# A change to a kernel

A Trainium2 kernel in raw Bass. Each change is traced through the code before it is run; then its result is given, and at the end why.

## The inputs

From the reference program:

~~~python
D_MODEL = 1024
BATCH = 1
SEQ = 512
DEPTH = 1
D_MIX = D_MODEL
HEAD_DIM = 64
ATTN_WIDTH = D_MIX // 2
CONV_WIDTH = D_MIX - ATTN_WIDTH
N_HEADS = ATTN_WIDTH // HEAD_DIM
N_KV_HEADS = 2
GQA_GROUP = N_HEADS // N_KV_HEADS
KV_WIDTH = N_KV_HEADS * HEAD_DIM
N_CONV_GROUPS = CONV_WIDTH // HEAD_DIM
WINDOW = 128
CONV_K = 3
IN_WIDTH = ATTN_WIDTH + 2 * KV_WIDTH + 3 * CONV_WIDTH
N_KEYS = 128
N_EXPERTS = N_KEYS * N_KEYS
PEER_HEADS = 8
PEER_TOPK = 16
D_KEY = 256
D_HALF = D_KEY // 2
PEER_CHUNK = 128
EPS = 1e-6
NEG = -1e30
DEPTH_2 = 2
N_MIXERS = 2
MLA_HEADS = 8
MLA_Q_LORA = 256
MLA_KV_LORA = 256
MLA_NOPE = 128
MLA_ROPE = 64
MLA_V = 128
ROPE_THETA = 10000.0
Q_BLOCK = 128
HGRN_HEADS = 8
HGRN_DK = D_MODEL // HGRN_HEADS
HGRN_DV = D_MODEL // HGRN_HEADS
HGRN_CHUNK = 64
D_FF = ((8 * D_MODEL // 3 + 255) // 256) * 256
D_PLE = 256
LN_EPS = 1e-5
RMS_EPS = 1e-6
DEEPNORM_ALPHA = (2 * DEPTH_2) ** 0.25
DEEPNORM_BETA = (8 * DEPTH_2) ** -0.25
_drawn_inputs = setup_inputs
def setup_inputs(seed=0):
    out = dict(first_inputs(seed))
    for name, value in second_inputs(seed + 1).items():
        if name != "x":
            out[name + "_2"] = value
    return out
def setup_inputs(seed=0):
    import zlib
    import numpy as np
    out = dict(_drawn_inputs(seed))
    spreads = {}
    factors = {'norm1_g': 3.454,
     'b_in': 3.007,
     'attn_sinks': 8.0,
     'attn_out_g': 5.021,
     'conv_out_g': 5.349,
     'b_out': 4.044,
     'norm2_g': 4.016,
     'final_g': 3.237,
     'mla_q_norm_2': 8.0,
     'mla_kv_norm_2': 8.0,
     'hgrn_lb_logits_2': 8.0,
     'hgrn_out_norm_2': 5.839}
    for name, (base, spread) in spreads.items():
        noise = np.random.default_rng([zlib.crc32(name.encode()), seed]).standard_normal(out[name].shape)
        drawn = base * np.exp(spread * noise) if base else spread * noise
        out[name] = __import__('jax').numpy.asarray(drawn.astype(out[name].dtype))
    for name, factor in factors.items():
        out[name] = (out[name] * factor).astype(out[name].dtype)
    return out
~~~

## The kernel

This version passes the check below. Parts that the changes do not touch are left out, as marked.

~~~python
import numpy as np
import concourse.bass as bass
from concourse import mybir
from contextlib import ExitStack
F32 = mybir.dt.float32
F32R = mybir.dt.float32r
U32 = mybir.dt.uint32
I32 = mybir.dt.int32
ALU = mybir.AluOpType
ACT = mybir.ActivationFunctionType
AX = mybir.AxisListType.X
PLANES = 74
P = 128
T = 512
D = 1024
KC = D // P
TB = T // P
RING = 4
SPLIT = 2
BLOCKS = 8
HEADS = 8
# ... lines 22 to 28 left out
FF = 22
ALPHA = (2 * 2) ** 0.25
NEG = -1e30
LOWEST = -3e38
CH = 64
# ... lines 34 to 40 stand in the diff
    PARTS += [(f"ffn_in{_i}", 2 * FF), (f"ffn_down{_i}", 24), (f"ple_proj{_i}", 2), (f"ple_gate{_i}", 8)]
FIRST = {}
NTILES = 0
for _name, _n in PARTS:
# ... lines 45 to 51 stand in the diff
_p = 0
# ... lines 53 to 71 stand in the diff
_n0 = 0
for _name, _n in SPLITS:
    SPL[_name] = _n0
# ... lines 75 to 81 stand in the diff
        ("attn_out_g", 4), ("conv_out_g", 4), ("b_out", 8), ("norm2_g", 8), ("final_g", 8), ("q_norm", 2),
        ("kv_norm", 2), ("lb", 16), ("out_norm", 8), ("ln_mix_g", 16), ("ln_mix_b", 16), ("ln_ffn_g", 16),
        ("ln_ffn_b", 16), ("inv_freq", 1), ("sin_sign", 1)]
# ... lines 85 to 92 left out
def build(nc, stream, ada_w, x_in, params, positions, ple_in, out, gate_map, gelu_map):
    with ExitStack() as ctx:
# ... lines 95 to 98 left out
        ps = ctx.enter_context(nc.psum_tensor("ps", [P, 8, T], F32))
        ring = [sb(f"ring{i}", [P, BLOCKS, P]) for i in range(RING)]
        whi = [sb(f"whi{i}", [P, BLOCKS, P], F32R) for i in range(SPLIT)]
        wlo = [sb(f"wlo{i}", [P, BLOCKS, P], F32R) for i in range(SPLIT)]
        X = sb("X", [P, KC, T])
# ... lines 104 to 107 left out
        parts = {name: [overlay(f"{name}_{side}", first, n, F32R) for side, first in zip(("hi", "lo"), PARTS_AT[name])]
# ... lines 109 to 125 left out
        eps = sb("eps", [P, 2])
# ... lines 127 to 135 left out
        hi_ready = sem("hi_ready")
        lo_ready = sem("lo_ready")
        tiles_started = sem("tiles_started")
        product_ready = sem("product_ready")
        bank_free = sem("bank_free")
# ... lines 141 to 156 left out
        rstd_spread = sem("rstd_spread")
        scaled_ready = sem("scaled_ready")
# ... lines 159 to 173 left out
        o_taken = sem("o_taken")
# ... lines 175 to 194 left out
        rope_ready = sem("rope_ready")
# ... lines 196 to 224 left out
        def col(name, j=0, n=1):
            return par[:, COL[name] + j:COL[name] + j + n]
        def plane(i):
            return A[:, i, :]
# ... lines 229 to 240 left out
        ADA_FIRST, ADA_RING, ADA_ROWS = 24, 0, (56, 58)
        ADA_BANKS = ((7, 1), (6, 5))
        def ada_group(g):
            first = ADA_FIRST + 8 * g if g < 4 else ADA_RING + 8 * ((g - 4) % 3)
# ... lines 245 to 258 left out
        gate_ring = A[:, GR:GR + 8, :].rearrange("p (h x) t -> p h (x t)", h=2)\
            .rearrange("p h (b n) -> p h b n", b=TB)
        accf = A[:, 64:72, :].rearrange("p a t -> p (a t)")
        staging = A[:, STAGE:STAGE + 32, :].rearrange("p a t -> p (a t)").rearrange("p (i t) -> p i t", i=NKEY)
        turned = accf[:, 2048:2048 + 4 * P].rearrange("p (a t) -> p a t", a=4)
# ... lines 264 to 270 stand in the diff
        FORGET, VALUE, OUT_GATE, QUERY = range(4)
        SLOTS = 8
        def two(first, h):
            return plane(first + h % 2)
        def out_gate(h):
            return plane((HGT, HGT + 1, HVF + 1)[h % 3])
        def states(h, c):
            first = HSTATE + 2 * (h % 2) + c // 4
            return A[:, first, c % 4 * P:c % 4 * P + P]
        def hi(name, j):
            return parts[name][0][:, j, :]
        def lo(name, j):
            return parts[name][1][:, j, :]
        NORM = {}
        NORM.update(norm1=(68, 72), heads=(68, 16), norm2=(68, 72), final=(68, 72),
                    cq=(68, 72), ckv=(68, 73), mix0=(68, 72), ffn0=(68, 72), mix1=(68, 72),
                    ffn1=(68, 72))
        AFTER = {"mix0": "mla", "ffn0": "ffn0", "mix1": "hgrn", "ffn1": "ffn1"}
        eps_col = {1e-6: eps[:, 0:1], 1e-5: eps[:, 1:2]}
        def sm(unit, c, n=1):
            return small[:, 64 + 16 * (unit % 2) + c:64 + 16 * (unit % 2) + c + n]
        LN = {"mix0": 0, "ffn0": 1, "mix1": 2, "ffn1": 3}
# ... lines 293 to 308 stand in the diff
            mm = nc.tensor.matmul
            def tile_in(tile, i=0):
                pe.wait_ge(split_ready, i + tile + 1)
                return whi[tile % SPLIT], wlo[tile % SPLIT]
            def three(out_, left, right, start, stop):
                (lh, ll), (rh, rl) = left, right
                first = mm(out_, lh, rh, start=start, stop=False)
                mm(out_, lh, rl, start=False, stop=False)
                return first, mm(out_, ll, rh, start=False, stop=stop)
            def unsplit(name, ready, operand, k0=0, k1=KC):
                t, p = FIRST[name], PROD[name]
                for k in range(k0, k1):
                    if k == 0:
                        tile_in(t)
                        pe.wait_ge(bank_free, p + 1)
                    ready(k)
# ... lines 325 to 331 stand in the diff
                    pe.wait_ge(lo_ready, SPL[operand] + k + 1)
# ... lines 333 to 338 stand in the diff
                            begun.then_inc(tiles_started, 1)
                        if k == kb - 1:
                            last.then_inc(product_ready, 1)
            def linear(name, operand, kb=8, tiles=None, first=0, count=None, mean_of=None, begun=False,
                       fill=lambda: None, ready=None, whole=lambda k: X[:, k, :]):
                t0 = FIRST[tiles or name]
                p0 = p_first = PROD[name] + first
                pad = 8 * -(-kb // 8) if kb > 8 else kb
# ... lines 347 to 359 stand in the diff
                                tile_in(t0 + s, i * body)
                            wh, wl = (x[(t0 + s) % SPLIT][:, w, :] for x in (whi, wlo))
                            if p == p_first + released:
                                pe.wait_ge(lo_ready, SPL[operand] + b + 1)
                            begun, last = three(ps[:, p % 2, :], (wh, wl), (hi(operand, b), lo(operand, b)), b == 0,
                                                b == kb - 1)
                            if w == 0:
                                begun.then_inc(tiles_started, 1)
                        last.then_inc(product_ready, 1)
                loops = n // per
                if mean_of:
                    def mean(j, i=0):
                        pe.wait_ge(residual_ready, i * per + RES[mean_of] + j + 1)
# ... lines 373 to 386 left out
                elif loops > 1:
                    if name in RELEASED:
                        some(t0, p0, 0, per, released=True)
                    with pe.Fori(int(name in RELEASED), loops) as i:
                        some(t0, p0, i, per)
# ... lines 392 to 398 stand in the diff
            def sums(name):
                k = SUMMED[name]
                g = NUMBER[name]
                if g >= 2:
                    pe.wait_ge(root_ready, g - 1)
                for j in range(k):
                    c = NSQ[name] + j
                    pe.wait_ge(sq_ready, c + 1)
                    out_, left = ps[:, 2 + g % 2, :], ones[:]
                    if name in PACKED:
                        out_, left = ps[0:32, 2 + g % 2, :], PACKED[name][:, 28 - 4 * j:60 - 4 * j]
                    mm(out_, left, plane(NORM[name][0] + c % 4), start=j == 0, stop=j == k - 1).then_inc(sq_used, 1)
            def spread(name):
                pe.wait_ge(rstd_ready, NUMBER[name] + 1)
                for j in range(SUMMED[name]):
                    if j >= 2:
                        pe.wait_ge(scaled_ready, SCALED[name] + j - 1)
                    mm(ps[:, 4 + j % 2, :], spread_halves[:, j, :], A[0:32, NORM[name][1], :], start=True, stop=True)\
                        .then_inc(spread_ready, 1)
            def spread_rstd(name):
                pe.wait_ge(rstd_ready, NUMBER[name] + 1)
                for tb in range(TB):
                    row = slice(32 * tb, 32 * tb + 1)
                    mm(blocked_rstd(name)[:, tb, :], ones[row, :], A[row, NORM[name][1], 0:P], start=True, stop=True)\
                        .then_inc(rstd_spread, 1)
            def ada_sum(g):
                part = g // 2
                tiles, loaded, value = ada_group(g)
# ... lines 427 to 456 left out
            def win_scores(u):
# ... lines 458 to 460 left out
                lo = P if n == 0 else 0
# ... lines 462 to 535 left out
            def up_step(t, i, s, k):
# ... lines 537 to 540 left out
                wh, wl = (x[(FIRST["up"] + t + s) % SPLIT][:, k, :] for x in (whi, wlo))
                begun, last = three(ps[:, p % 2, :], (wh, wl), (hi("norm2", k), lo("norm2", k)), k == 0, k == KC - 1)
# ... lines 543 to 546 left out
            def expert_up(first, n):
                def pair(i):
# ... lines 549 to 557 left out
            for tb in range(TB):
# ... lines 559 to 567 left out
                with pe.Fori(0, AMONG[tb] // 2) as i:
                    for s in range(2):
                        for k in range(KC):
                            up_step(done, i, s, k)
                            for m in range(toks // KC):
                                at = s * toks + k * toks // KC + m
# ... lines 574 to 582 left out
            pe.wait_ge(bank_free, 2 + PROD["up"] + NKEY)
            pe.wait_ge(gate_bank_free, 2 + P)
            pe.wait_ge(route_taken, TB)
            def expert_down(n0, i=0):
                for s in range(4):
                    n = n0 + s
                    t = FIRST["down"] + n
                    wh, wl = tile_in(t, i * 4)
                    pe.wait_ge(mixed_lo, i * 4 + n + 1)
                    for d in range(8):
                        begun, last = three(ps[:, d, :], (wh[:, d, :], wl[:, d, :]), (hi("mixed", s), lo("mixed", s)),
                                            n == 0, n == NKEY - 1)
                        if d == 0:
                            begun.then_inc(tiles_started, 1)
# ... lines 597 to 601 left out
            expert_down(NKEY - 4)
            pe.wait_ge(residual_ready, RES["peer"] + 4)
            pe.wait_ge(sums_ready, KC)
# ... lines 605 to 621 stand in the diff
                    out_ = ps[:, 2 + g, 0:(n + 1) * P]
                    mm(out_, A[:, QN + h, n * P:(n + 1) * P], A[:, KN + h, 0:(n + 1) * P], start=True, stop=False)
                    r = slice(64 * g, 64 * g + 64)
# ... lines 625 to 636 stand in the diff
                for g in range(2):
                    for kb in range(n + 1):
# ... lines 639 to 644 stand in the diff
                    for kb in range(n + 1):
# ... lines 646 to 652 stand in the diff
                for q in range(q0, q1):
                    p, t = PROD[f"ple_proj{i}"] + q, FIRST[f"ple_proj{i}"] + q // 4
                    if q % 4 == 0:
                        tile_in(t)
                    pe.wait_ge(bank_free, p + 1)
                    for b in range(2):
                        wh, wl = (x[t % SPLIT][:, q % 4 * 2 + b, :] for x in (whi, wlo))
                        if q == 0:
                            pe.wait_ge(lo_ready, SPL[f"p{i}"] + b + 1)
                        begun, last = three(ps[:, p % 2, :], (wh, wl), (hi(f"p{i}", b), lo(f"p{i}", b)), b == 0, b == 1)
                        if q % 4 == 0 and b == 0:
                            begun.then_inc(tiles_started, 1)
                    last.then_inc(product_ready, 1)
            def ffn_and_ple(i):
                spread_rstd(f"mix{i}")
                linear(f"ffn_in{i}", f"mix{i}", ready=lambda k: pe.wait_ge(h_ready, KC * LN[f"mix{i}"] + k + 1))
# ... lines 669 to 675 left out
                linear(f"ple_gate{i}", f"ffn{i}", ready=lambda k: pe.wait_ge(h_ready, KC * LN[f"ffn{i}"] + k + 1))
            ffn_and_ple(0)
            def hgrn_part(h, part, k0, k1):
                t, p = FIRST["hgrn"] + 4 * h + part, PROD["hgrn"] + 4 * h + part
                for k in range(k0, k1):
                    if k == 0:
                        tile_in(t)
                        pe.wait_ge(bank_free, p + 1)
                    if h == 0 and part == VALUE:
                        pe.wait_ge(lo_ready, SPL["x_hgrn"] + k + 1)
                    wh, wl = (x[t % SPLIT][:, k, :] for x in (whi, wlo))
                    begun, last = three(ps[:, p % 2, :], (wh, wl), (hi("x_hgrn", k), lo("x_hgrn", k)), k == 0,
# ... lines 688 to 734 left out
            def hgrn_o_part(q, k0, k1):
                t, p = FIRST["hgrn_o"] + q, PROD["hgrn_o"] + q
                for k in range(k0, k1):
# ... lines 738 to 741 left out
                    wh, wl = (x[t % SPLIT][:, k, :] for x in (whi, wlo))
                    begun, last = three(ps[:, p % 2, :], (wh, wl), (hi("o_hgrn", k), lo("o_hgrn", k)), k == 0,
# ... lines 744 to 753 left out
            for i in range(HEADS + 2):
                a, b, c = i, i - 1, i - 2
                for s in range(SLOTS):
# ... lines 757 to 776 left out
                    if 0 <= b < HEADS:
# ... lines 778 to 782 left out
                        if s == 1:
                            pe.wait_ge(bank_free, 2 + PROD["hgrn"] + 4 * b + VALUE + 1)
# ... lines 785 to 797 left out
        def _(act):
            fn = nc.scalar.activation
            def take(name, j, out_, func=ACT.Copy, **kw):
                p = PROD[name] + j
# ... lines 802 to 807 stand in the diff
                for j in range(k):
                    c = NSQ[name] + j
                    if c >= 4:
# ... lines 811 to 816 stand in the diff
                        rows = slice(32 * tb, 32 * tb + 32)
                        last = fn(A[rows, NORM[name][1], 0:P], ps[rows, 2 + g % 2, tb * P:(tb + 1) * P], ACT.Sqrt,
                                  scale=1.0 / width, bias=eps_col[eps][rows])
                    last.then_inc(root_ready, 1)
                else:
                    rows = slice(0, 32 if name in PACKED else P)
                    fn(A[rows, NORM[name][1], :], ps[rows, 2 + g % 2, :], ACT.Sqrt, scale=1.0 / width,
                       bias=eps_col[eps][rows]).then_inc(root_ready, 1)
            def high(name, src, ready, func=ACT.Copy, **kw):
                for j in range(dict(SPLITS)[name]):
                    ready(j)
                    fn(hi(name, j), src(j), func, **{k: x(j) for k, x in kw.items()}).then_inc(hi_ready, 1)
# ... lines 829 to 834 left out
            act.sem_inc(bank_free, 2)
            act.sem_inc(gate_bank_free, 2)
            act.wait_ge(params_loaded, 16)
            fn(cs[:], col("c", 0, 8), ACT.Silu).then_inc(silu_ready, 1)
# ... lines 839 to 846 left out
            high("norm1", lambda j: plane(TMPH + j), lambda j: act.wait_ge(scaled_ready, SCALED["norm1"] + j + 1),
# ... lines 848 to 851 left out
            def attention(base, n_units, exps, turned_out, o_out, extra=lambda u: None, first=lambda: None):
                for u in range(n_units):
                    if u == 0:
                        exps(0)
                        first()
                    b = base + u
                    act.wait_ge(pt_ready, b + 1)
                    if b - base >= 2:
                        act.wait_ge(o_ready, b - 1)
                    turned_out(u)
                    if u + 1 < n_units:
                        exps(u + 1)
                    extra(u)
                    act.wait_ge(o_ready, b + 1)
                    o_out(u)
            def win_exps(u):
                n, kv = divmod(u, 2)
                lo = P if n == 0 else 0
# ... lines 870 to 878 left out
            def win_turned(u):
                kbs = [1] if u < 2 else [0, 1]
                src = ps[:, 4:6, :].rearrange("p b (h k) -> p (b h) k", h=4)
                dst = A[:, PT[u % 2]:PT[u % 2] + 2, :].rearrange("p a (h k) -> p (a h) k", h=4)
                if u < 2:
                    src = src.rearrange("p (g k) t -> p g k t", k=2)[:, :, 1, :]
# ... lines 885 to 936 left out
            for tb in range(TB):
# ... lines 938 to 956 left out
                with act.Fori(0, AMONG[tb] // 2) as i:
                    for s in range(2):
                        for b in range(toks // 4):
                            at = s * toks + 4 * b
# ... lines 961 to 973 left out
            def high_mixed(n, i=0, load=True):
                act.wait_ge(mixed_ready, i * 8 + n + 1)
                if n >= 4:
                    act.wait_ge(tiles_started, i * 8 + FIRST["down"] + n - 2)
                fn(hi("mixed", n % 4), plane(UR + n % 8), ACT.Copy).then_inc(mixed_hi, 1)
# ... lines 979 to 988 left out
            for q in range(2):
                act.wait_ge(gate_stored[q], 16 * TB)
# ... lines 991 to 996 left out
            act.wait_ge(gate_stored[2], 16 * TB)
# ... lines 998 to 1000 left out
            act.wait_ge(gate_stored[3], 16 * TB)
# ... lines 1002 to 1009 left out
                for n in range(8, 16):
                    high_mixed(n, i)
            for n in range(last, NKEY):
# ... lines 1013 to 1038 stand in the diff
                for g in range(2):
                    last = fn(A[:, MPROBS[m % 2] + g, 0:(n + 1) * P], ps[:, 2 + g, 0:(n + 1) * P], ACT.Exp,
# ... lines 1041 to 1054 stand in the diff
                i = LN[name]
                norm(name, lambda j: plane(CENTER + j), lambda j: act.wait_ge(centered_ready, KC * i + j + 1), D, 1e-5)
                rooted()
                bias = [col(b, KC * int(name[-1]) + j) for j in range(KC)]
                for j in range(KC):
                    scaled(j)
                    act.wait_ge(scaled_ready, SCALED[name] + j + 1)
                    fn(X[:, j, :], X[:, j, :], ACT.Identity, bias=bias[j]).then_inc(h_ready, 1)
                high(name, lambda j: X[:, j, :], lambda j: act.wait_ge(h_ready, KC * i + j + 1))
            def ffn_and_ple(f):
                act.wait_ge(residual_ready, RES[AFTER[f"mix{f}"]] + KC)
                act.dma_start(A[:, PRAW:PRAW + 2, :], ple_in[f]).then_inc(p_loaded, 16)
                layer_norm(f"mix{f}", "ln_mix_g", "ln_mix_b")
                with act.Fori(0, FF // 2) as i:
                    for j in range(2):
                        p = PROD[f"ffn_in{f}"] + 2 * j
                        act.wait_ge(product_ready, i * 4 + p + 1)
                        fn(plane(SG + j), ps[:, p % 2, :], ACT.Silu).then_inc(bank_free, 1)
                        act.wait_ge(product_ready, i * 4 + p + 2)
                        fn(plane(UU + j), ps[:, (p + 1) % 2, :], ACT.Copy).then_inc(bank_free, 1)
                        act.wait_ge(ff_ready, i * 2 + FF * f + j + 1)
                        fn(parts[f"ff{f}"][0][:, bass.ds(i * 2 + j, 1), :], gated[:, j:j + 1, :], ACT.Copy)\
                            .then_inc(hi_ready, 1)
                high(f"p{f}", lambda j: plane(PRAW + j), lambda j: act.wait_ge(p_loaded, 16 * (f + 1)))
# ... lines 1079 to 1162 left out
        def _(dve):
            v = nc.vector
            own = Steps(dve, dve_step)
            def taken(name, j):
                dve.wait_ge(bank_free, 2 + PROD[name] + j + 1)
            def inverse(name):
                dve.wait_ge(root_ready, NUMBER[name] + 1)
                r = A[:, NORM[name][1], 0:P] if name in BLOCKED else A[0:32 if name in PACKED else P, NORM[name][1], :]
                v.reciprocal(r, r).then_inc(rstd_ready, 1)
            def scaled(name, j, src, gain, dst):
                if name in BLOCKED:
                    rstd, src, dst = blocked_rstd(name), by_tb(src), by_tb(dst)
                    dve.wait_ge(rstd_spread, TB * (BLOCKED.index(name) + 1))
                elif name in PACKED:
                    rstd = ps[:, 4 + j % 2, :]
                    dve.wait_ge(spread_ready, KC * list(PACKED).index(name) + j + 1)
                else:
                    rstd = plane(NORM[name][1])
                    dve.wait_ge(rstd_ready, NUMBER[name] + 1)
                v.scalar_tensor_tensor(out=dst, in0=src, scalar=gain, in1=rstd, op0=ALU.mult, op1=ALU.mult)\
                    .then_inc(scaled_ready, 1)
            def low(name, j, src, shift=None):
                dve.wait_ge(hi_ready, SPL[name] + j + 1)
                h = hi(name, j).bitcast(F32)
                if shift is None:
                    ins = v.tensor_tensor(lo(name, j), src, h, ALU.subtract)
                else:
                    ins = v.scalar_tensor_tensor(out=lo(name, j), in0=src, scalar=shift, in1=h, op0=ALU.add,
                                                 op1=ALU.subtract)
                ins.then_inc(lo_ready, 1)
# ... lines 1193 to 1453 left out
            v.tensor_scalar(plane(COS), k, -1.0, float(np.pi / 2), ALU.mult, ALU.add).then_inc(rope_in, 1)
            def mix(n, i=0):
# ... lines 1456 to 1478 left out
            own.do(v.tensor_scalar(plane(SIN), plane(SIN), col("sin_sign"), None, ALU.mult))
            inverse("final")
            dve.wait_ge(residual_ready, RES["peer"] + KC)
            for j in range(KC):
# ... lines 1483 to 1495 stand in the diff
                a, b = A[:, main:main + n, :], A[:, swapped:swapped + n, :]
                own.wait()
                own.do(v.tensor_tensor(a, a, plane(COS).unsqueeze(1).broadcast_to([P, n, T]), ALU.mult))
                own.do(v.tensor_tensor(b, b, plane(SIN).unsqueeze(1).broadcast_to([P, n, T]), ALU.mult))
                own.wait()
# ... lines 1501 to 1511 stand in the diff
                own.wait()
                own.do(v.tensor_reduce(sm(m, 0, 2), ps[:, 2:4, 0:(n + 1) * P], AX, ALU.max))
# ... lines 1514 to 1520 stand in the diff
                for g in range(2):
                    a = A[:, MPROBS[m % 2] + g, 0:(n + 1) * P]
                    last = v.tensor_scalar(a, a, sm(m, 12 + g), None, ALU.mult)
                last.then_inc(probs_ready, 1)
            mla_shift(0)
            for m in range(16):
# ... lines 1527 to 1533 stand in the diff
                    taken(stage, j)
                    v.scalar_tensor_tensor(out=X[:, j, :], in0=X[:, j, :], scalar=ALPHA, in1=plane(tmp + j),
                                           op0=ALU.mult, op1=ALU.add).then_inc(residual_ready, 1)
            def layer_norm(name, gain, bias):
# ... lines 1538 to 1549 left out
            def ffn_and_ple(f):
                layer_norm(f"mix{f}", "ln_mix_g", "ln_mix_b")
                ff_hi, ff_lo = parts[f"ff{f}"]
                with dve.Fori(0, FF // 2) as i:
                    for j in range(2):
                        dve.wait_ge(bank_free, i * 4 + 2 + PROD[f"ffn_in{f}"] + 2 * j + 2)
                        v.tensor_tensor(gated[:, j, :], plane(SG + j), plane(UU + j), ALU.mult).then_inc(ff_ready, 1)
                        dve.wait_ge(hi_ready, i * 2 + SPL[f"ff{f}"] + j + 1)
                        v.tensor_tensor(ff_lo[:, bass.ds(i * 2 + j, 1), :], gated[:, j:j + 1, :],
                                        ff_hi[:, bass.ds(i * 2 + j, 1), :].bitcast(F32), ALU.subtract)\
                            .then_inc(lo_ready, 1)
                for j in range(2):
                    low(f"p{f}", j, plane(PRAW + j))
                dve.wait_ge(h_ready, KC * LN[f"mix{f}"] + KC)
# ... lines 1564 to 1794 left out
        def _(sp):
# ... lines 1796 to 1838 left out
            for j in range(KC):
                sp.wait_ge(residual_ready, RES["ple1"] + j + 1)
                sp.dma_start(out[:, j, :], X[:, j, :]).then_inc(stored, 16)
# ... lines 1842 to 1846 left out
def by_output(w, pad=0):
    b = blocks(w).transpose(1, 0, 2, 3)
    if pad:
        b = np.concatenate([b, np.zeros((b.shape[0], pad, P, P), b.dtype)], axis=1)
    return b.reshape(-1, P, P)
def columns(v, n=None):
    return np.asarray(v).reshape(-1, P).T
def kernel(**inputs):
# ... lines 1855 to 1857 left out
    parts = {}
# ... lines 1859 to 1865 left out
    parts["keys"] = keys.reshape(16, P, P).transpose(0, 2, 1)
    u = a["peer_u"].reshape(NKEY, P, KC, P).transpose(0, 2, 3, 1)
    parts["up"] = u.reshape(-1, P, P)
# ... lines 1869 to 1881 stand in the diff
        parts[f"ffn_in{i}"] = by_output(w)
        parts[f"ffn_down{i}"] = by_output(a["ffn_w_down_2"][i], pad=24 - FF)
        parts[f"ple_gate{i}"] = by_output(a["ple_w_gate_2"][i])
# ... lines 1885 to 1892 left out
    cols = dict(
# ... lines 1894 to 1897 left out
        q_norm=columns(a["mla_q_norm_2"]), kv_norm=columns(a["mla_kv_norm_2"]), lb=columns(a["hgrn_lb_logits_2"]),
# ... lines 1899 to 1919 left out
~~~

## The check

Each version is built for the chip and then run in the instruction-level simulator with its race detector on. The run must end, and the outputs must be finite and agree with the reference within bounds. A version can fail by a data race, a semaphore race, a deadlock, NaN or inf, wrong values, a read of memory that it has not written, or a refusal by the build. The simulator fills memory that was never written with NaN and refuses most reads of bytes that still belong to an earlier tile.

## Change 1, to the kernel above

~~~diff
--- before.py
+++ after.py
@@ -34,7 +34,7 @@
 NCH = T // CH
 LEVELS = 6
 PARTS = [("w_in", 18), ("w_v", 1), ("w_out", 8), ("w_query", 16), ("keys", 2), ("up", NKEY), ("down", NKEY)]
-PARTS += [("dqkv", 6), ("uq", 4), ("uv", 2), ("uk", 2), ("w_o", 8)]
+PARTS += [("dqkv", 6), ("uv", 2), ("qk", 6), ("w_o", 8)]
 for _i in range(2):
     if _i:
         PARTS += [("hgrn", 32), ("hgrn_o", 8)]
@@ -45,7 +45,7 @@
     FIRST[_name] = NTILES
     NTILES += _n
 PRODUCTS = [("w_in", 19), ("w_out", 8), ("w_query", 16), ("keys", 16), ("up", NKEY)]
-PRODUCTS += [("dqkv", 6), ("uq", 16), ("uv", 8), ("uk", 8), ("w_o", 8), ("ffn_in0", 2 * FF), ("ffn_down0", 8),
+PRODUCTS += [("dqkv", 6), ("uv", 8), ("qk", 24), ("w_o", 8), ("ffn_in0", 2 * FF), ("ffn_down0", 8),
              ("ple_proj0", 8), ("ple_gate0", 8), ("hgrn", 32), ("hgrn_o", 8), ("ffn_in1", 2 * FF),
              ("ffn_down1", 8), ("ple_proj1", 8), ("ple_gate1", 8)]
 PROD = {}
@@ -53,19 +53,16 @@
 for _name, _n in PRODUCTS:
     PROD[_name] = _p
     _p += _n
-NORMS = [("norm1", KC), ("heads", KC), ("norm2", KC), ("final", KC), ("cq", 2), ("ckv", 2), ("mix0", KC), ("ffn0", KC),
+NORMS = [("norm1", KC), ("heads", KC), ("norm2", KC), ("final", KC), ("ckv", 2), ("cq", 2), ("mix0", KC), ("ffn0", KC),
          ("mix1", KC), ("ffn1", KC)]
 SUMMED = dict(NORMS)
-EASED = {}
-for _q in range(2):
-    EASED[PROD["uv"] + 8 + _q] = 2 + PROD["uv"] + (PROD["uv"] + _q) % 2 + 1
 NUMBER = {_name: _i for _i, (_name, _) in enumerate(NORMS)}
 NSQ = {}
 _s0 = 0
 for _name, _n in NORMS:
     NSQ[_name] = _s0
     _s0 += _n
-SPLITS = [("norm1", 8), ("mix", 8), ("norm2", 8), ("x_mla", 8), ("cq", 2), ("ckv", 2), ("o_mla", 8), ("mix0", 8),
+SPLITS = [("norm1", 8), ("mix", 8), ("norm2", 8), ("x_mla", 8), ("ckv", 2), ("cq", 2), ("o_mla", 8), ("mix0", 8),
           ("ff0", FF), ("p0", 2), ("ffn0", 8), ("x_hgrn", 8), ("o_hgrn", 8), ("mix1", 8), ("ff1", FF), ("p1", 2),
           ("ffn1", 8)]
 SPL = {}
@@ -75,7 +72,7 @@
     _n0 += _n
 PARTS_AT = dict(mixed=(32, 36), norm1=(0, 8), mix=(0, 8), norm2=(0, 8), x_mla=(0, 8),
                 cq=(32, 36), ckv=(34, 38),
-                o_mla=(24, 32), mix0=(0, 8), ff0=(22, 44), ffn0=(22, 30), p0=(16, 18), x_hgrn=(0, 8),
+                o_mla=(22, 8), mix0=(0, 8), ff0=(22, 44), ffn0=(22, 30), p0=(16, 18), x_hgrn=(0, 8),
                 o_hgrn=(56, 64), mix1=(0, 8), ff1=(22, 44), ffn1=(22, 30), p1=(16, 18))
 HFF = 20
 COLS = [("c", 8), ("b_ada", 48), ("norm1_g", 8), ("b_in", 18), ("b_v", 1), ("sinks", 8), ("conv_w", 12),
@@ -264,7 +261,7 @@
         hot2, hot1 = (hots[:, a, :].rearrange("p (s i) -> p s i", s=4) for a in range(2))
         routed = accf[:, 1664:2048].rearrange("p (a t) -> p a t", a=3)
         DOWN, COS, SIN, ANG, POS, CQN, CKN, QN, QR, QS, KN, VM, OM = 16, 64, 65, 66, 71, 27, 29, 40, 48, 52, 56, 0, 8
-        MPROBS, MPT = (64, 66), (68, 70)
+        MPROBS, MPT = (16, 18), (68, 70)
         TMPO, CENTER, SG, UU, TMPD, TMPG, TMPP, PRAW = 40, 56, 16, 18, 0, 40, 48, 66
         HQ, HLF, HK, HVF, HG, HKH, HKT, HV, HGT, HE, HM, HMASK = 16, 18, 20, 22, 24, 26, 27, 28, 30, 32, 44, 46
         HSTATE, HO, HSQ, HRS = 48, 52, 54, 55
@@ -293,16 +290,30 @@
         spread_halves = A[0:32, PQ:PQ + 2, :].rearrange("p a (j m) -> p (a j) m", m=P)
         SCALED = NSQ
         PACKED = {"heads": pick_halves}
-        BLOCKED = ("norm2", "final", "cq", "ckv", "mix0", "ffn0", "mix1", "ffn1")
+        BLOCKED = ("norm2", "final", "ckv", "cq", "mix0", "ffn0", "mix1", "ffn1")
         def by_tb(ap):
             return ap.rearrange("p (b t) -> p b t", b=TB)
         def blocked_rstd(name):
-            at = P if name == "ckv" else 0
+            at = P if name == "cq" else 0
             return ps[:, 4:8, at:at + P]
         RELEASED = ("w_query", "dqkv", "ffn_in0", "ple_gate0", "ffn_in1", "ple_gate1")
         UNSPLIT = ("w_query", "dqkv", "ffn_in0", "ple_gate0", "hgrn", "ffn_in1", "ple_gate1")
         RES = {"w_out": 0, "peer": 8, "mla": 16, "ffn0": 24, "ple0": 32, "hgrn": 40, "ffn1": 48, "ple1": 56}
         WIN_ORDER = (0, 2, 1, 3)
+        def qk_product(i):
+            t, j = divmod(i, 4)
+            if t % 3 == 1:
+                return "ckv", KN + 4 * (t // 3) + j
+            pair = (0, 0, 1, 2, 0, 3)[t]
+            return "cq", (QR + pair, QS + pair, QN + 2 * pair, QN + 2 * pair + 1)[j]
+        PAIR_PRODUCTS = 6
+        ROTATED = (0, 8, 12, 20)
+        def mla_unit(m):
+            return TB - 1 - m % 4, m // 4
+        def unit_products(m):
+            n, pair = mla_unit(m)
+            first = PAIR_PRODUCTS * (pair + 1) + 2 * (m % 4)
+            return (first, first + 1) if pair < 3 and m % 4 < 3 else ()
         UNITS = 8
         @block.tensor
         def _(pe):
@@ -325,7 +336,7 @@
                     last = mm(ps[:, p % 2, :], ring[t % RING][:, k, :], operand(k), start=k == 0, stop=k == KC - 1)
                 if k1 == KC:
                     last.then_inc(product_ready, 1)
-            def by_token(tiles, operand, kb, p0):
+            def by_token(tiles, operand, kb, p0, first=lambda j: None):
                 pe.wait_ge(bank_free, 2 + p0)
                 for k in range(kb):
                     wh, wl = tile_in(FIRST[tiles] + k)
@@ -333,6 +344,8 @@
                     for j in range(2 * TB):
                         r, f = slice(j // 2 * P, j // 2 * P + P), slice(j % 2 * 4, j % 2 * 4 + 4)
                         right = tuple(x[:, f, :].rearrange("p b n -> p (b n)") for x in (wh, wl))
+                        if k == 0:
+                            first(j)
                         begun, last = three(ps[:, j, :], (hi(operand, k)[:, r], lo(operand, k)[:, r]), right, k == 0,
                                             k == kb - 1)
                         if j == 0:
@@ -347,13 +360,13 @@
                 n = dict(PRODUCTS)[name] if count is None else count
                 body = max(SPLIT, 2 * pad // 8)
                 per = body * 8 // pad
-                def some(t0, p0, i, np_, eased={}, released=False):
+                def some(t0, p0, i, np_, released=False):
                     for q in range(np_):
                         p = p0 + q
                         if q == 0 and released:
                             unsplit(name, ready, whole)
                             continue
-                        pe.wait_ge(bank_free, i * per + eased.get(p, p + 1))
+                        pe.wait_ge(bank_free, i * per + p + 1)
                         for b in range(kb):
                             s, w = divmod(q * pad + b, 8)
                             if w == 0:
@@ -392,7 +405,7 @@
                     if n > loops * per:
                         some(t0 + loops * body, p0 + loops * per, 0, n - loops * per)
                 else:
-                    some(t0, p0, 0, n, EASED)
+                    some(t0, p0, 0, n)
             def release(last):
                 pe.wait_ge(product_ready, last)
                 pe.sem_inc(tiles_started, 1)
@@ -605,17 +618,68 @@
             pe.sem_inc(tiles_started, 1)
             sums("final")
             spread_rstd("final")
-            linear("dqkv", "x_mla", ready=lambda k: pe.wait_ge(scaled_ready, SCALED["final"] + k + 1))
+            def down_product(q):
+                t, p = FIRST["dqkv"] + q, PROD["dqkv"] + q
+                tile_in(t)
+                pe.wait_ge(bank_free, p + 1)
+                for k in range(KC):
+                    if q == 1:
+                        pe.wait_ge(lo_ready, SPL["x_mla"] + k + 1)
+                    wh, wl = (x[t % SPLIT][:, k, :] for x in (whi, wlo))
+                    begun, last = three(ps[:, p % 2, :], (wh, wl), (hi("x_mla", k), lo("x_mla", k)), k == 0, k == KC - 1)
+                    if k == 0:
+                        begun.then_inc(tiles_started, 1)
+                last.then_inc(product_ready, 1)
+            unsplit("dqkv", lambda k: pe.wait_ge(scaled_ready, SCALED["final"] + k + 1), lambda k: X[:, k, :])
+            down_product(1)
+            down_product(2)
+            sums("ckv")
+            down_product(3)
+            spread_rstd("ckv")
+            down_product(4)
             sums("cq")
-            sums("ckv")
+            down_product(5)
             spread_rstd("cq")
-            spread_rstd("ckv")
-            linear("uq", "cq", kb=2)
-            by_token("uv", "ckv", 2, PROD["uv"])
-            linear("uk", "ckv", kb=2)
-            pe.wait_ge(bank_free, 2 + PROD["uk"] + 8)
+            by_token("uv", "ckv", 2, PROD["uv"],
+                     lambda j: pe.wait_ge(scaled_ready, SCALED["cq"] + 2) if j == 4 else None)
+            def qk(i):
+                t, p = FIRST["qk"] + i // 4, PROD["qk"] + i
+                operand, _ = qk_product(i)
+                if i % 4 == 0:
+                    tile_in(t)
+                if i < 2:
+                    pe.wait_ge(bank_free, 2 + PROD["uv"] + p % 2 + 1)
+                else:
+                    pe.wait_ge(bank_free, p + 1)
+                for b in range(2):
+                    if i == 0:
+                        pe.wait_ge(lo_ready, SPL["cq"] + b + 1)
+                    wh, wl = (x[t % SPLIT][:, i % 4 * 2 + b, :] for x in (whi, wlo))
+                    begun, last = three(ps[:, p % 2, :], (wh, wl), (hi(operand, b), lo(operand, b)), b == 0, b == 1)
+                    if i % 4 == 0 and b == 0:
+                        begun.then_inc(tiles_started, 1)
+                last.then_inc(product_ready, 1)
+            for i in range(PAIR_PRODUCTS):
+                qk(i)
+            def out_part(name, operand, q, k0, k1, starts):
+                t, p = FIRST[name] + q, PROD[name] + q
+                for k in range(k0, k1):
+                    if k == 0:
+                        tile_in(t)
+                        pe.wait_ge(bank_free, p + 1)
+                    pe.wait_ge(lo_ready, SPL[operand] + k + 1)
+                    wh, wl = (x[t % SPLIT][:, k, :] for x in (whi, wlo))
+                    begun, last = three(ps[:, p % 2, :], (wh, wl), (hi(operand, k), lo(operand, k)), k == 0, k == KC - 1)
+                    if k == starts:
+                        begun.then_inc(tiles_started, 1)
+                    if k == KC - 1:
+                        last.then_inc(product_ready, 1)
+            MLA_TAIL = {12: ((0, 0, 1), (0, 1, 2)), 13: ((0, 2, 3), (0, 3, 4)), 14: ((0, 4, 6), (1, 0, 2))}
             def mla_scores(m):
-                n, pair = divmod(m, 4)
+                n, pair = mla_unit(m)
+                if m % 4 == 0:
+                    pe.wait_ge(bank_free, 2 + PROD["qk"] + PAIR_PRODUCTS * (pair + 1))
+                    pe.wait_ge(rope_ready, 2 + pair)
                 pe.wait_ge(exp_ready, UNITS + m)
                 for g in range(2):
                     h = 2 * pair + g
@@ -625,12 +689,17 @@
                     last = mm(out_, A[r, QR + pair, n * P:(n + 1) * P], A[r, DOWN + 4, 0:(n + 1) * P], start=False,
                               stop=True)
                 last.then_inc(scores_ready, 1)
-            pe.wait_ge(rope_ready, 2)
+            def mla_between(m, half):
+                for i in unit_products(m)[half:half + 1]:
+                    qk(i)
+                for q, k0, k1 in MLA_TAIL.get(m, ())[half:half + 1]:
+                    out_part("w_o", "o_mla", q, k0, k1, 2 if q else 0)
             mla_scores(0)
             for m in range(16):
-                n, pair = divmod(m, 4)
+                n, pair = mla_unit(m)
                 if m + 1 < 16:
                     mla_scores(m + 1)
+                mla_between(m, 0)
                 pe.wait_ge(probs_ready, UNITS + m + 1)
                 pe.wait_ge(pt_taken, UNITS + m)
                 pv = A[:, MPROBS[m % 2]:MPROBS[m % 2] + 2, :]
@@ -639,6 +708,7 @@
                         last = nc.tensor.transpose(ps[:, 4 + g, kb * P:(kb + 1) * P], pv[:, g, kb * P:(kb + 1) * P],
                                                    ident[:])
                 last.then_inc(pt_ready, 1)
+                mla_between(m, 1)
                 pe.wait_ge(pt_taken, UNITS + m + 1)
                 pe.wait_ge(o_taken, UNITS + m)
                 for g in range(2):
@@ -646,7 +716,9 @@
                         last = mm(ps[:, 6, g * P:(g + 1) * P], A[:, VM + 2 * pair + g, kb * P:(kb + 1) * P],
                                   A[:, MPT[m % 2] + g, kb * P:(kb + 1) * P], start=kb == 0, stop=kb == n)
                 last.then_inc(o_ready, 1)
-            linear("w_o", "o_mla", mean_of="mla")
+            out_part("w_o", "o_mla", 0, 6, 8, 0)
+            out_part("w_o", "o_mla", 1, 2, 8, 2)
+            linear("w_o", "o_mla", mean_of="mla", begun=True)
             release(PROD["w_o"] + 8)
             sums("mix0")
             def ple_products(i, q0, q1):
@@ -802,6 +874,9 @@
                 act.wait_ge(product_ready, p + 1)
                 fn(out_, ps[:, p % 2, :], func, **kw).then_inc(bank_free, 1)
             def norm(name, src, ready, width, eps):
+                squares(name, src, ready)
+                root(name, width, eps)
+            def squares(name, src, ready):
                 k = SUMMED[name]
                 g = NUMBER[name]
                 fn(early_root[:, g:g + 1], ones[:, 0:1], ACT.Sqrt)
@@ -811,6 +886,9 @@
                         act.wait_ge(sq_used, c - 3)
                     ready(j)
                     fn(plane(NORM[name][0] + c % 4), src(j), ACT.Square).then_inc(sq_ready, 1)
+            def root(name, width, eps):
+                k = SUMMED[name]
+                g = NUMBER[name]
                 act.wait_ge(sq_used, NSQ[name] + k)
                 if name in BLOCKED:
                     for tb in range(TB):
@@ -1013,26 +1091,35 @@
                 high_mixed(n, load=n + 4 < NKEY)
             norm("final", lambda j: X[:, j, :], lambda j: act.wait_ge(residual_ready, RES["peer"] + j + 1), D, 1e-6)
             high("x_mla", lambda j: X[:, j, :], lambda j: act.wait_ge(scaled_ready, SCALED["final"] + j + 1))
-            for j in range(6):
-                take("dqkv", j, plane(DOWN + j))
-            norm("cq", lambda j: plane(DOWN + j), lambda j: act.wait_ge(bank_free, 2 + PROD["dqkv"] + j + 1), 256, 1e-6)
-            norm("ckv", lambda j: plane(DOWN + 2 + j), lambda j: act.wait_ge(bank_free, 2 + PROD["dqkv"] + 2 + j + 1), 256,
-                 1e-6)
+            def latent(j):
+                return plane(DOWN + j)
+            def latent_ready(j):
+                act.wait_ge(bank_free, 2 + PROD["dqkv"] + j + 1)
+            take("dqkv", 0, latent(0))
+            take("dqkv", 1, latent(1))
+            squares("ckv", latent, latent_ready)
+            take("dqkv", 2, latent(2))
+            root("ckv", 256, 1e-6)
+            take("dqkv", 3, latent(3))
+            squares("cq", lambda j: latent(2 + j), lambda j: latent_ready(2 + j))
+            take("dqkv", 4, latent(4))
+            root("cq", 256, 1e-6)
+            high("ckv", lambda j: plane(CKN + j), lambda j: act.wait_ge(scaled_ready, SCALED["ckv"] + j + 1))
+            take("dqkv", 5, latent(5))
             high("cq", lambda j: plane(CQN + j), lambda j: act.wait_ge(scaled_ready, SCALED["cq"] + j + 1))
-            high("ckv", lambda j: plane(CKN + j), lambda j: act.wait_ge(scaled_ready, SCALED["ckv"] + j + 1))
-            for j in range(16):
-                take("uq", j, plane(QN + j))
             def take_values(name, at, first):
                 for j in range(2 * TB):
                     act.wait_ge(product_ready, PROD[name] + at + j + 1)
                     fn(A[:, first + 4 * (j % 2):first + 4 * (j % 2) + 4, j // 2 * P:j // 2 * P + P],
                        ps[:, j, :].rearrange("p (h e) -> p h e", h=4), ACT.Copy).then_inc(bank_free, 1)
             take_values("uv", 0, VM)
-            for j in range(8):
-                take("uk", j, plane(KN + j))
+            def take_qk(i):
+                take("qk", i, plane(qk_product(i)[1]))
+            for i in range(PAIR_PRODUCTS):
+                take_qk(i)
             scale = 192 ** -0.5
             def mla_exps(m):
-                n, pair = divmod(m, 4)
+                n, pair = mla_unit(m)
                 act.wait_ge(shift_ready, UNITS + m + 1)
                 if m >= 2:
                     act.wait_ge(pt_ready, UNITS + m - 1)
@@ -1041,14 +1128,23 @@
                               bias=sm(m, g), scale=scale, accum_out=sm(m, 12 + g))
                 last.then_inc(exp_ready, 1)
             def mla_turned(m):
-                w = (m // 4 + 1) * P
+                w = (mla_unit(m)[0] + 1) * P
                 fn(A[:, MPT[m % 2]:MPT[m % 2] + 2, 0:w], ps[:, 4:6, 0:w], ACT.Copy).then_inc(pt_taken, 1)
             def mla_out(m):
-                n, pair = divmod(m, 4)
+                n, pair = mla_unit(m)
                 fn(A[:, OM + 2 * pair:OM + 2 * pair + 2, n * P:(n + 1) * P],
                    ps[:, 6, 0:2 * P].rearrange("p (c t) -> p c t", c=2), ACT.Copy).then_inc(o_taken, 1)
-            attention(UNITS, 16, mla_exps, mla_turned, mla_out)
-            high("o_mla", lambda j: plane(OM + j), lambda j: act.wait_ge(o_taken, UNITS + 16))
+            def high_pair(pair):
+                act.wait_ge(o_taken, UNITS + 4 * pair + 4)
+                for j in range(2 * pair, 2 * pair + 2):
+                    fn(hi("o_mla", j), plane(OM + j), ACT.Copy).then_inc(hi_ready, 1)
+            def mla_extra(m):
+                for i in unit_products(m):
+                    take_qk(i)
+                if m % 4 == 0 and m:
+                    high_pair(m // 4 - 1)
+            attention(UNITS, 16, mla_exps, mla_turned, mla_out, mla_extra)
+            high_pair(3)
             for j in range(KC):
                 take("w_o", j, plane(TMPO + j))
             def layer_norm(name, g, b, rooted=lambda: None, scaled=lambda j: None):
@@ -1483,13 +1579,10 @@
                 scaled("final", j, X[:, j, :], col("final_g", j), X[:, j, :])
             for j in range(KC):
                 low("x_mla", j, X[:, j, :])
-            inverse("cq")
-            for j in range(2):
-                scaled("cq", j, plane(DOWN + j), col("q_norm", j), plane(CQN + j))
-            inverse("ckv")
-            for j in range(2):
-                scaled("ckv", j, plane(DOWN + 2 + j), col("kv_norm", j), plane(CKN + j))
-            for name, first in (("cq", CQN), ("ckv", CKN)):
+            for name, at, gain, first in (("ckv", 0, "kv_norm", CKN), ("cq", 2, "q_norm", CQN)):
+                inverse(name)
+                for j in range(2):
+                    scaled(name, j, plane(DOWN + at + j), col(gain, j), plane(first + j))
                 for j in range(2):
                     low(name, j, plane(first + j))
             def rope(main, swapped, n):
@@ -1501,11 +1594,13 @@
                 v.tensor_tensor(a, a, b, ALU.add).then_inc(rope_ready, 1)
             taken("dqkv", 5)
             rope(DOWN + 4, DOWN + 5, 1)
-            taken("uq", 15)
-            rope(QR, QS, 4)
+            def rotate(pair):
+                taken("qk", ROTATED[pair] + 1)
+                rope(QR + pair, QS + pair, 1)
+            rotate(0)
             scale = 192 ** -0.5
             def mla_shift(m):
-                n, pair = divmod(m, 4)
+                n, pair = mla_unit(m)
                 dve.wait_ge(scores_ready, UNITS + m + 1)
                 d = ps[:, 2:4, n * P:(n + 1) * P]
                 own.do(v.tensor_tensor(d, d, diag_mask[:].unsqueeze(1).broadcast_to([P, 2, P]), ALU.add))
@@ -1514,7 +1609,7 @@
                 own.wait()
                 v.tensor_scalar(sm(m, 0, 2), sm(m, 0, 2), -scale, None, ALU.mult).then_inc(shift_ready, 1)
             def mla_probs(m):
-                n, pair = divmod(m, 4)
+                n, pair = mla_unit(m)
                 dve.wait_ge(exp_ready, UNITS + m + 1)
                 own.do(v.reciprocal(sm(m, 12, 2), sm(m, 12, 2)))
                 own.wait()
@@ -1527,7 +1622,12 @@
                 mla_probs(m)
                 if m + 1 < 16:
                     mla_shift(m + 1)
-            for j in range(KC):
+                if m % 4 == 1 and m > 4:
+                    for j in range(2 * (m // 4 - 1), 2 * (m // 4)):
+                        low("o_mla", j, plane(OM + j))
+                if m % 4 == 2 and m < 12:
+                    rotate(m // 4 + 1)
+            for j in range(6, KC):
                 low("o_mla", j, plane(OM + j))
             def residual(stage, tmp):
                 for j in range(KC):
@@ -1869,13 +1969,18 @@
     parts["down"] = a["peer_v"].reshape(NKEY, P, KC, P).transpose(0, 2, 1, 3).reshape(-1, P, P)
     w = a["mla_w_dqkv_2"][0]
     turn = np.r_[544:576, 512:544]
-    parts["dqkv"] = by_output(w[:, np.r_[0:576, 512:576, turn, turn]])
-    w = a["mla_w_uq_2"][0].reshape(256, HEADS, 192)
-    parts["uq"] = by_output(np.concatenate([w[:, :, 0:128].reshape(256, -1), w[:, :, 128:192].reshape(256, -1),
-                                            w[:, :, np.r_[160:192, 128:160]].reshape(256, -1)], axis=1))
+    parts["dqkv"] = by_output(w[:, np.r_[256:512, 0:256, 512:576, 512:576, turn, turn]])
+    wq = a["mla_w_uq_2"][0].reshape(256, HEADS, 192)
     w = a["mla_w_ukv_2"][0].reshape(256, HEADS, 256)
-    parts["uk"] = by_output(w[:, :, 0:128].reshape(256, -1))
     parts["uv"] = blocks(w[:, :, 128:256].reshape(256, -1)).reshape(-1, P, P)
+    turn = np.r_[160:192, 128:160]
+    def of_pair(p):
+        h = slice(2 * p, 2 * p + 2)
+        return [wq[:, h, 128:192].reshape(256, P), wq[:, h, turn].reshape(256, P), wq[:, h, 0:128].reshape(256, 2 * P)]
+    def of_keys(p):
+        return [w[:, 4 * p:4 * p + 4, 0:128].reshape(256, 4 * P)]
+    parts["qk"] = by_output(np.concatenate(of_pair(0) + of_keys(0) + of_pair(1) + of_pair(2) + of_keys(1) + of_pair(3),
+                                           axis=1))
     parts["w_o"] = by_output(a["mla_w_o_2"][0])
     for i in range(2):
         w = a["ffn_w_in_2"][i].reshape(D, 2, FF, P).transpose(0, 2, 1, 3).reshape(D, -1)
~~~

### Trace

1. The diff in order.
- PARTS/PRODUCTS: `uq`, `uv`, `uk` become `uv`, `qk`. EASED goes. NORMS, SPLITS and BLOCKED put `ckv` before `cq`.
- PARTS_AT: `o_mla=(22, 8)`. `MPROBS = (16, 18)`. `blocked_rstd` swaps the column offsets of cq and ckv.
- New helpers: `qk_product`, `mla_unit`, `unit_products`, `ROTATED`.
- PE: `by_token` gains a hook; dqkv is unrolled with the sums and spreads between products; `qk`, `out_part`, `mla_between` and `MLA_TAIL` are new; `w_o` ends with `begun=True`.
- ACT: `norm` splits into `squares` and `root`; takes are reordered; `high_pair` and `mla_extra` are new.
- DVE: loop order ckv then cq, `rotate`, and `low("o_mla")` inside the unit loop.
- Host: weight columns are reordered.

2. Tiles and weights. Tiles were 4+2+2 = 8 and are now 2+6 = 8. Products were 16+8+8 = 32 and are now 8+24 = 32, so later offsets hold. `qk` has 24 products of 2 blocks, which is 6 tiles of 8. `qk_product` for t = 0..5 gives cq pair 0, ckv KN+0..3, cq pair 1, cq pair 2, ckv KN+4..7, cq pair 3. The host list is pair 0, keys 0, pair 1, pair 2, keys 1, pair 3. Within a pair both give QR, QS, two QN. The dqkv columns put 256:512 first, and DVE uses `("ckv", 0, "kv_norm", CKN)`. These agree.

3. Can the dqkv chain block? PE runs products 0, 1, 2, then `sums("ckv")`. ACT takes 0 and 1 and squares them, so `sq_ready` arrives. ACT `take(2)` precedes `root("ckv")`; product 2 precedes the sums, so these waits form no cycle.
PE product 3 needs take 1, already done. `spread_rstd("ckv")` needs `rstd_ready` 5, from `inverse("ckv")` after `root`. Product 4 needs take 2. `sums("cq")` needs the squares after take 3. Product 5 needs take 3. ACT then does `root("cq")`, `high("ckv")`, take 5. DVE reaches `inverse("cq")` after `low("ckv")`, which needs that `high`. No cycle. Semaphore indices follow the new order: SCALED, SPL, NUMBER and BLOCKED all place ckv first.

4. Do the spreads collide in banks 4..7? ckv writes columns 0:128, where DVE read final's values; `rstd_ready` 5 comes from DVE after those reads. cq writes columns 128:256 in the same banks while DVE might still read ckv. PE waits for `rstd_ready` 6, from an inverse behind `low("ckv")`. That low waits on `hi_ready`, and ACT's high waits on both `scaled_ready` counts of ckv. Closed. The sums use bank 2 (g=4) and bank 3 (g=5).

5. `by_token` writes banks 0..7. Its `bank_free` wait covers take 5, which on ACT follows `root("cq")`, so banks 2 and 3 are free (the Trainium skill's VectorE and PSUM pages call ACT a strict FIFO). Banks 4..7 were read by DVE until `scaled("cq")`; the hook waits `SCALED["cq"] + 2` at j == 4. Then `qk(0)` and `qk(1)` wait `2 + PROD["uv"] + p % 2 + 1`, the take of exactly bank p % 2, for either parity. For i = 2, `p + 1` needs all of uv and qk(0) taken. Score banks 2 and 3 wait for six qk takes.

6. Is every operand present before its scores? Pair 0 needs QR, QS, QN0, QN1, KN0, KN1, which are i = 0..5. Units 0..2 run 6..11: KN2, KN3, QR1, QS1, QN2, QN3. Units 4..6 run 12..17: QR2, QS2, QN4, QN5, KN4, KN5. Units 8..10 run 18..23. `mla_scores(4)` waits 12 takes and `rope_ready` 3. DVE gives that in `rotate(1)` at m = 2, waiting for product 9, and ROTATED[1] = 8 is QR1. The last, `rotate(3)` at m = 10, waits for product 21, issued at unit 9. All consistent.

7. Deadlock in the loop? At unit m PE issues `scores(m+1)`, needing exp of unit m. ACT does `exps(m)` in trip m-1 before `extra(m-1)`. `qk(first)` at m needs the take of `first - 2`, done in `extra(m-1)`, whose products PE finished in trip m-1. `scores(4)` at m = 3 needs `extra(2)` and `rotate(1)`; DVE reaches the latter after `mla_shift(3)`, whose scores went out at m = 2. The waits run backwards in every case.

8. The o_mla split. `lo` at planes 8..15 coincides with OM = 8, so `low` subtracts in place, element by element at the same address. Does ACT still read OM then? `high` reads it first, and DVE waits its `hi_ready`. `high_pair(0)` runs at m = 4, after o_out(3). DVE lows come at m = 5 (0,1), 9 (2,3), 13 (4,5), and at the end (6,7). PE uses k = 0..3 at units 12 and 13 and k = 4,5 at unit 14, before probs(14); DVE reaches the m = 13 lows after `mla_shift(14)`, whose scores PE issued at m = 13. Fine.

9. Is a weight slot released too soon? w_o tile 0 increments `tiles_started` at k = 0, after qk ended at unit 10. For tile 1 `starts` is 2: its k = 0,1 run at unit 14 without an increment, tile 0 finishes k = 6,7 after the loop, and only then does k = 2 increment. So tile 0's slot is held to its end. Tile 1's split needs only tile 0's start. `product_ready` order stays 0, 1. The split engine's code and the `begun=True` branch are left out; the first two products equal one `per = 2` trip.

10. Plane overlaps. MPROBS 16..19 were raw latents, last read by `scaled("cq")`, before `shift_ready` of unit 0 on DVE. DOWN+4 = 20 stays clear. COS and SIN at 64 and 65 now survive for later rotations because MPROBS left. hi o_mla 22..29 meets CQN 27, 28 and CKN 29: their last readers are the cq and ckv lows, which precede the first attention unit. cq/ckv splits at 32..39 stay untouched now that o_mla has left 32..39. TMPO 40..47 overwrites QN only after all scores. Who else uses 22 and 23 at that time is in omitted lines; nothing printed does.

11. Forecast: no fault found. The riskiest access is tile 1 of w_o starting before tile 0 ends, closed by `2 if q else 0` in `mla_between` and by the final `out_part(..., 1, 2, 8, 2)`. Remaining doubt is in the omitted `begun` branch and loader. The version should pass.

Verdict before the run: it passes the check (chance of passing: 85 in 100).

### Result

The version passed the check. It also gave the right result on a Trainium2 chip.

## Why change 1 passed

A near version failed with a data race:

~~~text
PsumBankConflict: PSUM bank conflict (core 0): PE WRITE(ps) and the earlier DVE READ(ps) both use PSUM bank 4, partitions 0-31, and nothing orders them: the earlier instruction is DVE instruction #2062 and engine PE is only synchronized with DVE instructions through #2060.
[cut]
~~~

From that version to this one:

~~~diff
--- before.py
+++ after.py
@@ -337,5 +337,5 @@
                 if k1 == KC:
                     last.then_inc(product_ready, 1)
-            def by_token(tiles, operand, kb, p0):
+            def by_token(tiles, operand, kb, p0, first=lambda j: None):
                 pe.wait_ge(bank_free, 2 + p0)
                 for k in range(kb):
@@ -345,4 +345,6 @@
                         r, f = slice(j // 2 * P, j // 2 * P + P), slice(j % 2 * 4, j % 2 * 4 + 4)
                         right = tuple(x[:, f, :].rearrange("p b n -> p (b n)") for x in (wh, wl))
+                        if k == 0:
+                            first(j)
                         begun, last = three(ps[:, j, :], (hi(operand, k)[:, r], lo(operand, k)[:, r]), right, k == 0,
                                             k == kb - 1)
@@ -639,5 +641,6 @@
             down_product(5)
             spread_rstd("cq")
-            by_token("uv", "ckv", 2, PROD["uv"])
+            by_token("uv", "ckv", 2, PROD["uv"],
+                     lambda j: pe.wait_ge(scaled_ready, SCALED["cq"] + 2) if j == 4 else None)
             def qk(i):
                 t, p = FIRST["qk"] + i // 4, PROD["qk"] + i
~~~

The easiest place to break is `by_token("uv", "ckv", 2, PROD["uv"], ...)`. It writes `ps[:, j, :]` in all eight banks, while `blocked_rstd("cq")` keeps cq's factors in `ps[:, 4:8, 128:256]`, read by DVE's two `scaled("cq", ...)`.

DVE now finishes ckv, including `low`, before it starts cq. So the `lo_ready` waits in `by_token` reach only the ckv lows, and `spread_rstd("cq")` waits only for `inverse("cq")`. Neither covers the cq scalings. The `bank_free` wait follows ACT's takes, not those reads.

The hook does: `pe.wait_ge(scaled_ready, SCALED["cq"] + 2) if j == 4 else None`. `SCALED["cq"]` is 34, so PE waits for 36, both cq scalings, before its first write to bank 4.

The near version lacks only that hook. Its message names a PE write and an earlier DVE read (#2062) in bank 4, with PE synchronized through #2060. The message gives no code line for either instruction. PE already waits for `inverse("cq")`, so the hook newly orders it only behind the two cq scalings. That removed the conflict, so the read is a cq scaling; #2060 is likely `inverse("cq")`.

In the earlier kernel DVE ran all four scalings before any `low`, so the same `lo_ready` wait protected bank 4. The rule is in the message, and the PSUM page of the Trainium skill says two engines on one bank and quadrant collide.

The trace in hindsight. The forecast was right. Step 5 decided it: it found that DVE reads banks 4 to 7 until `scaled("cq")` and closed this with the hook, the very line the near version lacks.

Step 7 is false where it says the take of `first - 2` is "done in `extra(m-1)`". At units 4 and 8 the takes of products 10 and 16 come in `mla_extra(2)` and `mla_extra(6)`; at unit 0 the take of product 4 precedes the loop. All are earlier, so no cycle follows. Step 5 also cites the VectorE page for ACT's strict FIFO, which that page does not state; the PSUM page does, so the conclusion stands.

Step 11 named the w_o tile order as the riskiest access; the near run shows the bank 4 access was a live one. Step 9 and part of step 10 rested on left-out lines; the pass settles the doubt about the `begun` branch and the loader for this version.

To carry over. When a change reorders an engine's work so that a semaphore another engine waits on is raised earlier, check which reads of a PSUM bank that wait used to cover, and find the wait that covers them now before the bank is rewritten.
